# Trunk of attention, windowed pooling and product-key expert layers with final norm

A Trainium2 kernel in raw Bass, and a series of changes to it. Each change is traced through the code, then its result is given.

The kernel runs `windows = depth * NT` windows, one per layer and 128-token tile. Each window has a mix (norm, attention, pooling, output projection, expert search) and a stream of 64 ticks that gathers two expert rows per tick, takes their dot products, applies a GELU weight and accumulates. `streamed` interleaves on each of Tensor, Scalar and Vector the mix of window w with the stream of window w-1, its last head searches running on into the stream of window w: it emits the stream tick and then, through `advance`, every mix piece whose due tick has come. GpSimd gathers rows into a ring of ten and Sync loads weights and tables and stores the output. Buffers are reused (`tmp`, `cand`, `softT` and `normed` all lie in `buf3`), and explicit semaphores with running counts are meant to order every use. The traces take depth to be at least 2, so that the six late ticks of window 1 in `when` do not touch the last window.

## The inputs

The reference program's inputs, by name, type and shape:

~~~text
x: float32 [1, 256, 1024]
mix_norm: float32 [2, 1024]
w_in: float32 [2, 1024, 4096]
w_pool: float32 [2, 4, 128, 256]
pool_scale: float32 [2, 1024]
w_attn_up: float32 [2, 512, 1024]
w_out: float32 [2, 1024, 1024]
ffn_norm: float32 [2, 1024]
peer_wq: float32 [2, 1024, 2048]
peer_keys: float32 [2, 2, 128, 128]
peer_u: float32 [2, 16384, 1024]
peer_v: float32 [2, 16384, 1024]
final_norm: float32 [1024]
~~~

## The kernel

This version passes the check below.

~~~python
from contextlib import ExitStack
import numpy as np
import concourse.bass as bass
from concourse import mybir
F32 = mybir.dt.float32
U32 = mybir.dt.uint32
ALU = mybir.AluOpType
ACT = mybir.ActivationFunctionType
AX = mybir.AxisListType
P = 128
S = 256
NT = S // P
D = 1024
KC = D // P
HEADS, DH = 8, 64
WINDOWS = (2, 4, 8, 16)
NG = len(WINDOWS)
GOUT = D // NG
AW = HEADS * DH
NA = AW // P
PH, NK, TOPK = 8, 128, 16
NHP = 2 * PH
HK = PH * TOPK
EXPERTS = NK * NK
EPS = 1e-6
LOWEST = -3.0e38
MASKED = -1.0e30
BANK = 512
GELU_C = (2.0 / np.pi) ** 0.5
CW = 256
CHUNK = KC * CW
UPW = 512
C_P, C_Q, C_K, C_V, C_GATE = 0, 2, 4, 6, 8
C_UP = C_GATE + 8
C_OUT = C_UP + 2
C_PQ = C_OUT + 4
CHUNKS = C_PQ + 8
W_SLOTS = 4
HEAD_PAIRS = [(hd, hd + 2) for hd in range(HEADS) if hd % 4 < 2]
RING = 10
TICKS = HK // 2
DIAGS = 3
NEVER = 1 << 30
C_ID = 0
C_IOTA = C_ID + P
C_DIST = C_IOTA + TOPK
C_BAND = C_DIST + NT * S
C_END = C_BAND + NT * NG * NT * P
def constants():
    c = np.zeros((P, C_END), np.float32)
    c[:, C_ID:C_ID + P] = np.eye(P, dtype=np.float32)
    c[:, C_IOTA:C_IOTA + TOPK] = np.arange(TOPK)
    dist = c[:, C_DIST:C_BAND].reshape(P, NT, S)
    band = c[:, C_BAND:].reshape(P, NT, NG, NT, P)
    for tile in range(NT):
        q, k = np.arange(P)[:, None] + tile * P, np.arange(S)[None, :]
        dist[:, tile] = np.where(k <= q, k - q, MASKED)
        t, src = np.arange(P) + tile * P, np.arange(S)[:, None]
        for g, w in enumerate(WINDOWS):
            inside = (src <= t) & (src > t - w)
            m = np.where(inside, 1.0 / np.minimum(t + 1, w), 0.0) - (src == t)
            band[:, tile, g] = m.reshape(NT, P, P).transpose(1, 0, 2)
    return c
def weight_chunks(w_in, w_attn_up, w_out, peer_wq):
    depth = w_in.shape[0]
    def cut(w, width):
        k = w.shape[1] // P
        return w.reshape(depth, k, P, -1, width).transpose(0, 3, 2, 1, 4).reshape(depth, -1, P, k * width)
    return np.concatenate([cut(w_in, CW), cut(w_attn_up, UPW), cut(w_out, CW), cut(peer_wq, CW)], axis=1)
def build(nc, consts, chunks, uv, x, mix_norm, w_pool, pool_scale, ffn_norm, peer_keys, final_norm, out):
    depth = mix_norm.shape[0]
    windows = depth * NT
    with ExitStack() as ctx:
        def sb(name, shape, dt=F32):
            return ctx.enter_context(nc.sbuf_tensor(name, shape, dt))
        def sem(name):
            return ctx.enter_context(nc.semaphore(name))
        cst = sb("cst", [P, C_END])
        ident = cst[:, C_ID:C_ID + P]
        iota16 = cst[:, C_IOTA:C_IOTA + TOPK]
        xs = sb("xs", [P, NT * D])
        hn = sb("hn", [P, D])
        tok = sb("tok", [P, D])
        hT = sb("hT", [P, KC, P])
        gains = sb("gains", [2 * KC, P])
        gainT = sb("gainT", [P, 2, KC])
        gffn = sb("gffn", [P, D])
        pscale = sb("pscale", [P, D])
        wpool = sb("wpool", [P, NG, GOUT])
        keys = sb("keys", [P, 2, P])
        keysT = sb("keysT", [P, 2, NK])
        wring = sb("wring", [P, W_SLOTS, CHUNK])
        p_sb = sb("p_sb", [P, NT * AW])
        v_sb = sb("v_sb", [P, NT * AW])
        kT = sb("kT", [P, NA, S])
        qT = sb("qT", [P, NA, P])
        oT = qT
        mT = sb("mT", [P, NG, P])
        stat = sb("stat", [P, 3])
        smax = sb("smax", [P, HEADS])
        ssum = sb("ssum", [P, HEADS])
        srec = sb("srec", [P, HEADS])
        sv = sb("sv", [P, NHP, TOPK])
        si = sb("si", [P, NHP, TOPK], U32)
        sif = sb("sif", [P, 2, TOPK])
        cv = sb("cv", [P, TOPK])
        ci = sb("ci", [P, TOPK], U32)
        cab = sb("cab", [P, 2, TOPK], U32)
        cabf = sb("cabf", [P, 2, TOPK])
        picked = sb("picked", [P, 2, TOPK])
        cmax = sb("cmax", [P, 1])
        gsum = sb("gsum", [P, 1])
        prob = sb("prob", [P, 2, HK])
        expert = sb("expert", [P, 2, HK], U32)
        buf1 = sb("buf1", [P, 2 * D])
        gates = buf1[:, :]
        pqT = buf1[:, :].rearrange("p (a n) -> p a n", a=NHP)
        buf2 = sb("buf2", [P, HEADS * S])
        soft = buf2[:, :].rearrange("p (h n) -> p h n", h=HEADS)
        score = buf2[:, :].rearrange("p (a k) -> p a k", a=NHP)
        buf3 = sb("buf3", [P, HEADS * S])
        softT = buf3[:, :].rearrange("p (h n) -> p h n", h=HEADS)
        tmp = buf3[:, 0:D]
        cand = buf3[:, 0:TOPK * TOPK]
        ring = sb("ring", [P, RING, 2 * D])
        dots = sb("dots", [P, HK])
        half_p = sb("half_p", [P, HK])
        sq = sb("sq", [P, 2])
        arg = sb("arg", [P, 2])
        th = sb("th", [P, 2])
        wgt = sb("wgt", [P, HK])
        diag = sb("diag", [P, DIAGS, P])
        gelu_bias = sb("gelu_bias", [P, 1])
        abank = [ctx.enter_context(nc.psum_tensor(f"abank{i}", [P, BANK], F32)) for i in range(2)]
        vbank = [ctx.enter_context(nc.psum_tensor(f"vbank{i}", [P, BANK], F32)) for i in range(4)]
        ybank = [ctx.enter_context(nc.psum_tensor(f"ybank{i}", [P, BANK], F32)) for i in range(2)]
        row_landed = [sem(f"row_landed{i}") for i in range(RING)]
        w_landed = [sem(f"w_landed{i}") for i in range(W_SLOTS)]
        x_in = [sem(f"x_in{t}") for t in range(NT)]
        ident_in = sem("ident_in")
        tables_in = sem("tables_in")
        heads_in = sem("heads_in")
        wpool_in = sem("wpool_in")
        pscale_in = sem("pscale_in")
        gffn_in = sem("gffn_in")
        out_in = sem("out_in")
        w_used = sem("w_used")
        a_full, a_done = sem("a_full"), sem("a_done")
        v_full, v_done = sem("v_full"), sem("v_done")
        ssq_done = sem("ssq_done")
        rinv_done = sem("rinv_done")
        root_done = sem("root_done")
        hn_done = sem("hn_done")
        smax_done = sem("smax_done")
        exp_done = sem("exp_done")
        srec_done = sem("srec_done")
        soft_done = sem("soft_done")
        merged_done = sem("merged_done")
        x_mixed = sem("x_mixed")
        cmax_done = sem("cmax_done")
        top_exp = sem("top_exp")
        prob_ready = sem("prob_ready")
        expert_ready = sem("expert_ready")
        handed = sem("handed")
        dve_step = sem("dve_step")
        dot_done = sem("dot_done")
        act_step = sem("act_step")
        wgt_done = sem("wgt_done")
        diag_done = sem("diag_done")
        dve_summed = sem("dve_summed")
        pe_summed = sem("pe_summed")
        x_final = sem("x_final")
        normed_done = sem("normed_done")
        bias_set = sem("bias_set")
        def x_of(tile):
            return xs[:, tile * D:(tile + 1) * D]
        def normed(t):
            return buf3[:, t * D:(t + 1) * D]
        def blocks(b):
            return b[:, :].rearrange("p (k n) -> p k n", n=P)
        def when(w, tick):
            late = 6 if w == 1 and tick >= 19 else 0
            return TICKS * (w - 1) + tick + late
        def head_tick(w, h, step):
            if h == 0:
                return when(w, 51 + step)
            return when(w, 54 + 3 * (h - 1) + step) if w else 3 * (h - 1) + step
        def advance(running, tick):
            for mix in running:
                while mix[1] <= tick:
                    mix[1] = next(mix[0], NEVER)
        def streamed(mixes, stream_tick):
            running = [[mix, -NEVER] for mix in mixes]
            advance(running, -1)
            for t in range(windows * TICKS):
                stream_tick(t)
                advance(running, t)
        a_job, v_job, freed = {}, {}, {}
        def tensor_mix(pe, w):
            tile, layer = w % NT, w // NT
            sources = tile + 1
            def claim(kind):
                jobs, bank, done = (a_job, abank, a_done) if kind == "a" else (v_job, vbank, v_done)
                n = len(jobs)
                if n >= len(bank):
                    pe.wait_ge(done, n - len(bank) + 1)
                return bank[n % len(bank)]
            def filled(kind, name, ins):
                jobs, full = (a_job, a_full) if kind == "a" else (v_job, v_full)
                ins.then_inc(full, 1)
                jobs[w, name] = len(jobs) + 1
                return full, jobs[w, name]
            def turn(name, n, src):
                for k in range(0, n, 4):
                    b = claim("a")
                    for j in range(min(4, n - k)):
                        ins = pe.transpose(b[:, j * P:(j + 1) * P], src(k + j), ident)
                    filled("a", f"{name}{k // 4}", ins)
            def weights(c, width=CW):
                n = w * CHUNKS + c
                pe.wait_ge(w_landed[n % W_SLOTS], 16 * (n // W_SLOTS + 1))
                return wring[:, n % W_SLOTS, :].rearrange("p (k n) -> p k n", n=width)
            def through(c, ins):
                ins.then_inc(w_used, 1)
                freed[w * CHUNKS + c] = (w_used, sum(s is w_used for s, _ in freed.values()) + 1)
            def rows_by(c, kind, name, due):
                b = claim(kind)
                for m in range(2):
                    if m:
                        yield due + 1
                    wt = weights(c + m)
                    for k in range(KC):
                        ins = pe.matmul(b[:, m * CW:(m + 1) * CW], hT[:, k, :], wt[:, k, :],
                                        start=(k == 0), stop=(k == KC - 1))
                    if m == 0:
                        through(c, ins)
                freed[w * CHUNKS + c + 1] = filled(kind, name, ins)
            def cols_by(c, name, due):
                b = claim("a")
                for m in range(4):
                    if m == 2:
                        yield due + 1
                    wt = weights(c + m // 2)
                    lo = m % 2 * P
                    for k in range(KC):
                        ins = pe.matmul(b[:, m * P:(m + 1) * P], wt[:, k, lo:lo + P], hT[:, k, :],
                                        start=(k == 0), stop=(k == KC - 1))
                    if m == 1:
                        through(c, ins)
                freed[w * CHUNKS + c + 1] = filled("a", name, ins)
            yield when(w, 3)
            if w == 0:
                pe.wait_ge(ident_in, 16)
            if tile == 0:
                pe.wait_ge(heads_in, 48 * (layer + 1))
                b = claim("a")
                for a in range(2):
                    pe.transpose(b[:, a * P:(a + 1) * P], keys[:, a, :], ident)
                filled("a", "heads", pe.transpose(b[:, 2 * P:2 * P + 2 * KC], gains[:, :],
                                                  ident[0:2 * KC, 0:2 * KC]))
            pe.wait_ge(hn_done, 2 * w + 1)
            turn("h", KC, lambda k: hn[:, k * P:(k + 1) * P])
            yield when(w, 4)
            pe.wait_ge(a_done, a_job[w, "h1"])
            yield from rows_by(C_P, "a", "p", when(w, 4))
            yield when(w, 6)
            yield from cols_by(C_Q, "q", when(w, 6))
            yield when(w, 8)
            yield from cols_by(C_K, "k", when(w, 8))
            yield when(w, 10)
            yield from rows_by(C_V, "a", "v", when(w, 10))
            yield when(w, 12)
            pe.wait_ge(a_done, a_job[w, "k"])
            for n, heads in enumerate(HEAD_PAIRS):
                b = claim("v")
                for m, hd in enumerate(heads):
                    o, c = (hd % 2) * DH, hd // 2
                    ins = pe.matmul(b[:, m * S:m * S + sources * P], qT[o:o + DH, c, :],
                                    kT[o:o + DH, c, 0:sources * P], start=True, stop=True)
                filled("v", f"qk{n}", ins)
            if w == 0:
                pe.wait_ge(tables_in, 16)
            b = claim("a")
            for g in range(NG):
                for s in range(sources):
                    lo = C_BAND + ((tile * NG + g) * NT + s) * P
                    ins = pe.matmul(b[:, g * P:(g + 1) * P], p_sb[:, s * AW + g * P:s * AW + (g + 1) * P],
                                    cst[:, lo:lo + P], start=(s == 0), stop=(s == sources - 1))
            filled("a", "m", ins)
            for n in range(3):
                yield when(w, 13 + 2 * n)
                yield from rows_by(C_GATE + 2 * n, "a", f"gate{n}", when(w, 13 + 2 * n))
            yield when(w, 24)
            pe.wait_ge(a_done, a_job[w, "m"])
            pe.wait_ge(wpool_in, 16 * (layer + 1))
            for g in range(0, NG, 2):
                b = claim("v")
                for m in range(2):
                    ins = pe.matmul(b[:, m * GOUT:(m + 1) * GOUT], mT[:, g + m, :], wpool[:, g + m, :],
                                    start=True, stop=True)
                filled("v", f"pool{g // 2}", ins)
            yield when(w, 25)
            pe.wait_ge(soft_done, HEADS * (w + 1))
            for hd in range(0, HEADS, 2):
                b = claim("a")
                for m in range(2):
                    for s in range(sources):
                        ins = pe.transpose(b[:, m * S + s * P:m * S + (s + 1) * P],
                                           soft[:, hd + m, s * P:(s + 1) * P], ident)
                filled("a", f"soft{hd // 2}", ins)
            yield when(w, 26)
            yield from rows_by(C_GATE + 6, "a", "gate3", when(w, 26))
            yield when(w, 28)
            pe.wait_ge(a_done, a_job[w, "soft3"])
            b = claim("a")
            for hd in range(HEADS):
                o, c = (hd % 2) * DH, hd // 2
                for s in range(sources):
                    ins = pe.matmul(b[o:o + DH, c * P:(c + 1) * P],
                                    v_sb[:, s * AW + hd * DH:s * AW + (hd + 1) * DH],
                                    softT[:, hd, s * P:(s + 1) * P], start=(s == 0), stop=(s == sources - 1))
            filled("a", "o", ins)
            yield when(w, 30)
            pe.wait_ge(a_done, a_job[w, "o"])
            for n in range(2):
                if n:
                    yield when(w, 31)
                wt, b = weights(C_UP + n, UPW), claim("v")
                for c in range(NA):
                    ins = pe.matmul(b[:, :], oT[:, c, :], wt[:, c, :], start=(c == 0), stop=(c == NA - 1))
                freed[w * CHUNKS + C_UP + n] = filled("v", f"up{n}", ins)
            yield when(w, 34)
            pe.wait_ge(merged_done, 2 * (w + 1))
            turn("merged", KC, lambda k: hn[:, k * P:(k + 1) * P])
            yield when(w, 36)
            pe.wait_ge(a_done, a_job[w, "merged1"])
            yield from rows_by(C_OUT, "v", "out0", when(w, 36))
            yield when(w, 38)
            yield from rows_by(C_OUT + 2, "v", "out1", when(w, 38))
            yield when(w, 44)
            pe.wait_ge(hn_done, 2 * w + 2)
            turn("g", KC, lambda k: hn[:, k * P:(k + 1) * P])
            yield when(w, 46)
            pe.wait_ge(a_done, a_job[w, "g1"])
            for n in range(4):
                due = when(w, 46 + 2 * n)
                yield due
                yield from cols_by(C_PQ + 2 * n, f"pq{n}", due)
                pe.wait_ge(a_done, a_job[w, f"pq{n}"])
                b = claim("a")
                for m in range(4):
                    ins = pe.matmul(b[:, m * NK:(m + 1) * NK], pqT[:, 4 * n + m, :], keysT[:, m % 2, :],
                                    start=True, stop=True)
                filled("a", f"score{n}", ins)
        def tensor_tick(pe, t):
            w, n = t // TICKS, t % TICKS
            if n == 0:
                pe.wait_ge(x_final, 2 * w)
            pe.wait_ge(diag_done, t + 1)
            for m in range(2):
                ins = pe.matmul(ybank[m][:, :], diag[:, t % DIAGS, :],
                                ring[:, (2 * t + 1) % RING, D + m * BANK:D + (m + 1) * BANK],
                                start=(n == 0), stop=(n == TICKS - 1))
            ins.then_inc(pe_summed, 1)
        def scalar_mix(act, w):
            tile, layer = w % NT, w // NT
            width = (tile + 1) * P
            def bank(name):
                act.wait_ge(a_full, a_job[w, name])
                return abank[(a_job[w, name] - 1) % len(abank)]
            def copy_out(name, dst, view=blocks, func=ACT.Copy, scale=1.0):
                act.activation(dst, view(bank(name)), func, scale=scale).then_inc(a_done, 1)
            def flat(b):
                return b[:, :]
            def squares(n):
                act.activation(gates[:, 0:D], x_of(tile), ACT.Square, accum_out=stat[:, 0:1]).then_inc(ssq_done, 1)
            def scaled(n):
                act.wait_ge(rinv_done, 2 * w + n + 1)
                act.activation(stat[:, 2:3], stat[:, 1:2], ACT.Sqrt).then_inc(root_done, 1)
                act.wait_ge(root_done, 2 * w + n + 1)
                act.activation(hn[:, :], x_of(tile), ACT.Copy, scale=stat[:, 2:3]).then_inc(hn_done, 1)
            def turned(name, n):
                for half in range(2):
                    b = bank(f"{name}{half}")
                    for j in range(4):
                        k = 4 * half + j
                        ins = act.activation(hT[:, k, :], b[:, j * P:(j + 1) * P], ACT.Copy,
                                             scale=gainT[:, n, k:k + 1])
                    ins.then_inc(a_done, 1)
            def gate(c):
                copy_out(f"gate{c}", gates[:, c * BANK:(c + 1) * BANK], flat, ACT.Tanh, 0.5)
            def top(h):
                act.wait_ge(cmax_done, PH * w + h + 1)
                act.activation(prob[:, w % 2, h * TOPK:(h + 1) * TOPK], cv[:, :], ACT.Exp, bias=cmax[:, 0:1],
                               accum_out=gsum[:, 0:1]).then_inc(top_exp, 1)
            yield when(w, 1)
            if w < NT:
                act.wait_ge(x_in[w], 16)
            else:
                act.wait_ge(x_final, 2 * (w - NT + 1))
            squares(0)
            yield when(w, 2)
            if w > 0:
                act.wait_ge(handed, w)
            scaled(0)
            yield when(w, 3)
            if tile == 0:
                b = bank("heads")
                act.activation(keysT[:, :, :], blocks(b)[:, 0:2, :], ACT.Copy)
                act.activation(gainT[:, :, :], b[:, 2 * P:2 * P + 2 * KC].rearrange("p (n k) -> p n k", n=2),
                               ACT.Copy).then_inc(a_done, 1)
                act.wait_ge(a_done, a_job[w, "heads"])
            turned("h", 0)
            yield when(w, 6)
            copy_out("p", p_sb[:, tile * AW:(tile + 1) * AW], flat)
            yield when(w, 8)
            copy_out("q", qT[:, :, :], scale=DH ** -0.5)
            yield when(w, 10)
            copy_out("k", kT[:, :, tile * P:(tile + 1) * P])
            yield when(w, 12)
            copy_out("v", v_sb[:, tile * AW:(tile + 1) * AW], flat)
            yield when(w, 13)
            copy_out("m", mT[:, :, :])
            for c in range(3):
                yield when(w, 15 + 2 * c)
                gate(c)
            for n, hd in enumerate(hd for heads in HEAD_PAIRS for hd in heads):
                if n % 4 == 0:
                    yield when(w, 21 + n // 4)
                act.wait_ge(smax_done, HEADS * w + n + 1)
                act.activation(soft[:, hd, 0:width], soft[:, hd, 0:width], ACT.Exp, bias=smax[:, hd:hd + 1],
                               accum_out=ssum[:, hd:hd + 1]).then_inc(exp_done, 1)
            yield when(w, 23)
            act.wait_ge(srec_done, w + 1)
            for hd in range(HEADS):
                act.activation(soft[:, hd, 0:width], soft[:, hd, 0:width], ACT.Copy,
                               scale=srec[:, hd:hd + 1]).then_inc(soft_done, 1)
            yield when(w, 25)
            for hd in range(0, HEADS, 2):
                copy_out(f"soft{hd // 2}", softT[:, hd:hd + 2, 0:width],
                         lambda b: b[:, :].rearrange("p (h n) -> p h n", n=S)[:, :, 0:width])
            yield when(w, 28)
            gate(3)
            yield when(w, 29)
            copy_out("o", oT[:, :, :])
            yield when(w, 35)
            for half in range(2):
                copy_out(f"merged{half}", hT[:, 4 * half:4 * half + 4, :], scale=0.5)
            yield when(w, 41)
            act.wait_ge(x_mixed, 2 * (w + 1))
            act.wait_ge(merged_done, 2 * (w + 1))
            squares(1)
            yield when(w, 42)
            scaled(1)
            yield when(w, 45)
            turned("g", 1)
            for n in range(4):
                yield when(w, 47 + 2 * n)
                copy_out(f"pq{n}", pqT[:, 4 * n:4 * n + 4, :])
                copy_out(f"score{n}", score[:, 4 * n:4 * n + 4, :])
                if n == 2:
                    top(0)
            for h in range(1, PH):
                yield head_tick(w, h, 2)
                top(h)
        def scalar_tick(act, t):
            w, n = t // TICKS, t % TICKS
            both = slice(2 * n, 2 * n + 2)
            if n % (TOPK // 2) == 0:
                act.wait_ge(prob_ready, PH * w + n // (TOPK // 2) + 1)
            act.wait_ge(dot_done, 2 * (t + 1))
            act.activation(sq[:, :], dots[:, both], ACT.Square).then_inc(act_step, 1)
            for j in (2 * n, 2 * n + 1):
                ins = act.activation(half_p[:, j:j + 1], dots[:, j:j + 1], ACT.Copy, scale=prob[:, w % 2, j:j + 1])
            act.wait_ge(act_step, 4 * t + 1)
            act.activation(arg[:, :], sq[:, :], ACT.Identity, scale=0.044715 * GELU_C,
                           bias=gelu_bias[:, 0:1]).then_inc(act_step, 1)
            act.wait_ge(act_step, 4 * t + 2)
            for j in range(2):
                ins = act.activation(th[:, j:j + 1], arg[:, j:j + 1], ACT.Tanh, scale=dots[:, 2 * n + j:2 * n + j + 1])
            ins.then_inc(act_step, 1)
            act.wait_ge(act_step, 4 * t + 3)
            for j, done in ((1, act_step), (0, wgt_done)):
                at = slice(2 * n + j, 2 * n + j + 1)
                act.activation(wgt[:, at], th[:, j:j + 1], ACT.Identity, scale=half_p[:, at],
                               bias=half_p[:, at]).then_inc(done, 1)
            act.wait_ge(act_step, 4 * t + 4)
            if t >= DIAGS:
                act.wait_ge(pe_summed, t - DIAGS + 1)
            act.activation(diag[:, t % DIAGS, :], ident, ACT.Copy,
                           scale=wgt[:, 2 * n + 1:2 * n + 2]).then_inc(diag_done, 1)
        steps = [0]
        def step(ins):
            ins.then_inc(dve_step, 1)
            steps[0] += 1
        def settle(dve):
            dve.wait_ge(dve_step, steps[0])
        def inverse_mean(dve, m):
            dve.wait_ge(ssq_done, m + 1)
            step(dve.tensor_scalar(stat[:, 1:2], stat[:, 0:1], 1.0 / D, EPS, ALU.mult, ALU.add))
            settle(dve)
            dve.reciprocal(stat[:, 1:2], stat[:, 1:2]).then_inc(rinv_done, 1)
        def vector_mix(dve, w):
            tile, layer = w % NT, w // NT
            width = (tile + 1) * P
            def bank(name):
                dve.wait_ge(v_full, v_job[w, name])
                return vbank[(v_job[w, name] - 1) % len(vbank)]
            def search(vals, idxs, data, each):
                for lo in (0, 8):
                    if lo:
                        for r in each:
                            step(dve.match_replace(data(r), vals(r)[:, 0:8], data(r), LOWEST))
                        settle(dve)
                    for r in each:
                        step(dve.max(vals(r)[:, lo:lo + 8], data(r)))
                    settle(dve)
                    for r in each:
                        step(dve.max_index(idxs(r)[:, lo:lo + 8], vals(r)[:, lo:lo + 8], data(r)))
                    settle(dve)
            def key_search(h):
                dve.wait_ge(a_done, a_job[w, f"score{h // 2}"])
                search(lambda r: sv[:, r, :], lambda r: si[:, r, :], lambda r: score[:, r, :],
                       range(2 * h, 2 * h + 2))
            def sum_search(h):
                sums = cand.rearrange("p (i j) -> p i j", i=TOPK)
                step(dve.tensor_tensor(sums, sv[:, 2 * h, :].unsqueeze(2).to_broadcast([P, TOPK, TOPK]),
                                       sv[:, 2 * h + 1, :].unsqueeze(1).to_broadcast([P, TOPK, TOPK]), ALU.add))
                step(dve.tensor_copy(sif[:, :, :], si[:, 2 * h:2 * h + 2, :]))
                settle(dve)
                if PH * w + h:
                    dve.wait_ge(top_exp, PH * w + h)
                search(lambda r: cv[:, :], lambda r: ci[:, :], lambda r: cand, range(1))
                dve.tensor_scalar(cmax[:, :], cv[:, 0:1], -1.0, None, ALU.mult).then_inc(cmax_done, 1)
                step(dve.tensor_scalar(cab[:, 0, :], ci[:, :], 4, None, ALU.logical_shift_right))
                step(dve.tensor_scalar(cab[:, 1, :], ci[:, :], TOPK - 1, None, ALU.bitwise_and))
                settle(dve)
                step(dve.tensor_copy(cabf[:, :, :], cab[:, :, :]))
                settle(dve)
            def pick(h):
                hot = cand.rearrange("p (k i) -> p k i", i=TOPK)
                for a in range(2):
                    step(dve.tensor_tensor(hot, cabf[:, a, :].unsqueeze(2).to_broadcast([P, TOPK, TOPK]),
                                           iota16.unsqueeze(1).to_broadcast([P, TOPK, TOPK]), ALU.is_equal))
                    settle(dve)
                    step(dve.tensor_tensor(hot, hot, sif[:, a, :].unsqueeze(1).to_broadcast([P, TOPK, TOPK]),
                                           ALU.mult))
                    settle(dve)
                    step(dve.tensor_reduce(picked[:, a, :], hot, AX.X, ALU.add))
                    settle(dve)
                step(dve.scalar_tensor_tensor(out=picked[:, 0, :], in0=picked[:, 0, :], scalar=float(NK),
                                              in1=picked[:, 1, :], op0=ALU.mult, op1=ALU.add))
                settle(dve)
                dve.tensor_scalar(expert[:, w % 2, h * TOPK:(h + 1) * TOPK], picked[:, 0, :],
                                  float(layer * EXPERTS), None, ALU.add).then_inc(expert_ready, 1)
            def weigh_heads(h):
                mine = prob[:, w % 2, h * TOPK:(h + 1) * TOPK]
                dve.wait_ge(top_exp, PH * w + h + 1)
                step(dve.reciprocal(gsum[:, :], gsum[:, :]))
                settle(dve)
                dve.tensor_scalar(mine, mine, gsum[:, 0:1], 0.5, ALU.mult, ALU.mult).then_inc(prob_ready, 1)
            yield when(w, 2)
            inverse_mean(dve, 2 * w)
            if w == 0:
                dve.wait_ge(tables_in, 16)
            for n, heads in enumerate(HEAD_PAIRS):
                if n % 2 == 0:
                    yield when(w, 20 + n // 2)
                b = bank(f"qk{n}")
                for m, hd in enumerate(heads):
                    slope = 2.0 ** (-8.0 * (hd + 1) / HEADS)
                    ins = dve.scalar_tensor_tensor(
                        out=soft[:, hd, 0:width], in0=cst[:, C_DIST + tile * S:C_DIST + tile * S + width],
                        scalar=slope, in1=b[:, m * S:m * S + width], op0=ALU.mult, op1=ALU.add)
                ins.then_inc(v_done, 1)
                dve.wait_ge(v_done, v_job[w, f"qk{n}"])
                for hd in heads:
                    dve.tensor_reduce(smax[:, hd:hd + 1], soft[:, hd, 0:width], AX.X, ALU.max,
                                      negate=True).then_inc(smax_done, 1)
            yield when(w, 23)
            dve.wait_ge(exp_done, HEADS * (w + 1))
            dve.reciprocal(srec[:, :], ssum[:, :]).then_inc(srec_done, 1)
            yield when(w, 26)
            dve.wait_ge(pscale_in, 16 * (layer + 1))
            for n in range(2):
                cols = slice(n * BANK, (n + 1) * BANK)
                dve.tensor_tensor(hn[:, cols], bank(f"pool{n}")[:, :], pscale[:, cols],
                                  ALU.mult).then_inc(v_done, 1)
            dve.wait_ge(v_done, v_job[w, "pool1"])
            dve.wait_ge(a_done, a_job[w, "gate1"])
            step(dve.scalar_tensor_tensor(out=hn[:, :], in0=gates[:, 0:D], scalar=1.0, in1=hn[:, :],
                                          op0=ALU.add, op1=ALU.mult))
            yield when(w, 32)
            dve.wait_ge(a_done, a_job[w, "gate3"])
            for n in range(2):
                cols = slice(n * BANK, (n + 1) * BANK)
                dve.scalar_tensor_tensor(out=tmp[:, cols], in0=gates[:, D + n * BANK:D + (n + 1) * BANK], scalar=1.0,
                                         in1=bank(f"up{n}")[:, :], op0=ALU.add, op1=ALU.mult).then_inc(v_done, 1)
                settle(dve)
                dve.wait_ge(v_done, v_job[w, f"up{n}"])
                dve.tensor_tensor(hn[:, cols], hn[:, cols], tmp[:, cols], ALU.add).then_inc(merged_done, 1)
            yield when(w, 40)
            for n in range(2):
                part = x_of(tile)[:, n * BANK:(n + 1) * BANK]
                dve.tensor_tensor(part, part, bank(f"out{n}")[:, :], ALU.add).then_inc(x_mixed, 1)
            dve.wait_ge(x_mixed, 2 * (w + 1))
            dve.sem_inc(v_done, 2)
            yield when(w, 42)
            inverse_mean(dve, 2 * w + 1)
            for h in range(PH):
                yield head_tick(w, h, 0)
                key_search(h)
                yield head_tick(w, h, 1)
                sum_search(h)
                yield head_tick(w, h, 2)
                pick(h)
                weigh_heads(h)
        def hand_over(dve, w):
            dve.wait_ge(hn_done, 2 * w + 2)
            dve.wait_ge(gffn_in, 16 * (w // NT + 1))
            dve.tensor_tensor(tok[:, :], hn[:, :], gffn[:, :], ALU.mult).then_inc(handed, 1)
            dve.wait_ge(handed, w + 1)
        def dot(dve, g):
            at = g % HK
            dve.wait_ge(row_landed[g % RING], 16 * (g // RING + 1))
            dve.scalar_tensor_tensor(out=ring[:, g % RING, 0:D], in0=ring[:, g % RING, 0:D], scalar=1.0,
                                     in1=tok[:, :], op0=ALU.mult, op1=ALU.mult,
                                     accum_out=dots[:, at:at + 1]).then_inc(dot_done, 1)
        def weighted(dve, t):
            w, n = t // TICKS, t % TICKS
            dve.wait_ge(wgt_done, t + 1)
            if n:
                dve.wait_ge(dve_summed, t)
            else:
                dve.wait_ge(x_mixed, 2 * (w + 1))
            total = x_of(w % NT)
            dve.scalar_tensor_tensor(out=total, in0=ring[:, 2 * t % RING, D:2 * D], scalar=wgt[:, 2 * n:2 * n + 1],
                                     in1=total, op0=ALU.mult, op1=ALU.add).then_inc(dve_summed, 1)
        def close(dve, w):
            dve.wait_ge(dve_summed, TICKS * (w + 1))
            dve.wait_ge(pe_summed, TICKS * (w + 1))
            for m in range(2):
                part = x_of(w % NT)[:, m * BANK:(m + 1) * BANK]
                dve.tensor_tensor(part, part, ybank[m][:, :], ALU.add).then_inc(x_final, 1)
        def vector_tick(dve, t):
            w, n = t // TICKS, t % TICKS
            if n == 0:
                hand_over(dve, w)
            dot(dve, 2 * t)
            if t:
                weighted(dve, t - 1)
            dot(dve, 2 * t + 1)
            if n == 0 and w:
                close(dve, w - 1)
        def final_scalar(act, tile):
            w = windows - NT + tile
            act.wait_ge(x_final, 2 * (w + 1))
            act.activation(gates[:, 0:D], x_of(tile), ACT.Square, accum_out=stat[:, 0:1]).then_inc(ssq_done, 1)
            yield TICKS * (windows - 1) + 18
            act.wait_ge(rinv_done, 2 * windows + tile + 1)
            act.activation(stat[:, 2:3], stat[:, 1:2], ACT.Sqrt).then_inc(root_done, 1)
        def final_vector(dve, tile):
            inverse_mean(dve, 2 * windows + tile)
            yield TICKS * (windows - 1) + 19
            dve.wait_ge(root_done, 2 * windows + tile + 1)
            dve.wait_ge(gffn_in, 16 * (depth + 1))
            dve.scalar_tensor_tensor(out=normed(tile), in0=x_of(tile), scalar=stat[:, 2:3], in1=gffn[:, :],
                                     op0=ALU.mult, op1=ALU.mult).then_inc(normed_done, 1)
        def first_final(part, due):
            yield due
            yield from part
        with nc.Block(no_gpsimd_drain=True) as block:
            @block.tensor
            def _(pe):
                streamed([tensor_mix(pe, w) for w in range(windows)], lambda t: tensor_tick(pe, t))
            @block.scalar
            def _(act):
                act.wait_ge(bias_set, 1)
                streamed([scalar_mix(act, w) for w in range(windows)]
                         + [first_final(final_scalar(act, 0), TICKS * (windows - 1) + 16)],
                         lambda t: scalar_tick(act, t))
                for _ in final_scalar(act, 1):
                    pass
            @block.vector
            def _(dve):
                dve.memset(gelu_bias[:, :], GELU_C).then_inc(bias_set, 1)
                streamed([vector_mix(dve, w) for w in range(windows)]
                         + [first_final(final_vector(dve, 0), TICKS * (windows - 1) + 17)],
                         lambda t: vector_tick(dve, t))
                weighted(dve, windows * TICKS - 1)
                close(dve, windows - 1)
                for _ in final_vector(dve, 1):
                    pass
            @block.gpsimd
            def _(pool):
                for g in range(windows * HK):
                    w, at = g // HK, g % HK
                    if at % TOPK == 0:
                        pool.wait_ge(expert_ready, PH * w + at // TOPK + 1)
                    if g >= RING and g % 2 == 0:
                        pool.wait_ge(dve_summed, (g - RING) // 2 + 1)
                    elif g >= RING:
                        pool.wait_ge(pe_summed, (g - RING) // 2 + 1)
                    pool.indirect_dma_start(
                        ring[:, g % RING, :], None, uv,
                        bass.IndirectOffsetOnAxis(ap=expert[:, w % 2, at:at + 1], axis=0)
                    ).then_inc(row_landed[g % RING], 16)
            @block.sync
            def _(sp):
                def chunk(w, c):
                    n = w * CHUNKS + c
                    if n >= W_SLOTS:
                        sp.wait_ge(*freed[n - W_SLOTS])
                    sp.dma_start(wring[:, n % W_SLOTS, :], chunks[w // NT, c, :, :]).then_inc(w_landed[n % W_SLOTS], 16)
                def heads(layer):
                    for n, g in enumerate((mix_norm, ffn_norm)):
                        sp.dma_start(gains[n * KC:(n + 1) * KC, :],
                                     g[layer, :].rearrange("(k p) -> k p", p=P)).then_inc(heads_in, 16)
                    sp.dma_start(keys[:, :, :], peer_keys[layer].rearrange("a n d -> n a d")).then_inc(heads_in, 16)
                def everywhere(dst, row, signal):
                    sp.dma_start(dst[:, :], row.to_broadcast([P, D])).then_inc(signal, 16)
                sp.dma_start(x_of(0), x[0, 0:P, :]).then_inc(x_in[0], 16)
                sp.dma_start(cst[:, 0:C_DIST], consts[:, 0:C_DIST]).then_inc(ident_in, 16)
                for w in range(windows):
                    tile, layer = w % NT, w // NT
                    if tile == 0:
                        if layer:
                            sp.wait_ge(a_full, a_job[w - NT, "heads"])
                        heads(layer)
                    for c in range(CHUNKS):
                        chunk(w, c)
                        if w == 0 and c == C_Q:
                            sp.dma_start(cst[:, C_DIST:], consts[:, C_DIST:]).then_inc(tables_in, 16)
                        if tile == 0 and c == C_GATE:
                            if layer:
                                sp.wait_ge(v_full, v_job[w - 1, "pool1"])
                                sp.wait_ge(v_done, v_job[w - 1, "pool1"])
                            sp.dma_start(wpool[:, :, :], w_pool[layer].rearrange("g c o -> c g o")
                                         ).then_inc(wpool_in, 16)
                            everywhere(pscale, pool_scale[layer:layer + 1, :], pscale_in)
                        if tile == 0 and c == C_UP:
                            if layer:
                                sp.wait_ge(handed, NT * layer)
                            everywhere(gffn, ffn_norm[layer:layer + 1, :], gffn_in)
                        if w == 0 and c == C_PQ:
                            sp.dma_start(x_of(1), x[0, P:, :]).then_inc(x_in[1], 16)
                sp.wait_ge(handed, windows)
                everywhere(gffn, final_norm.unsqueeze(0), gffn_in)
                for t in range(NT):
                    sp.wait_ge(normed_done, t + 1)
                    sp.dma_start(out[0, t * P:(t + 1) * P, :], normed(t)).then_inc(out_in, 16)
                sp.wait_ge(out_in, 16 * NT)
def kernel(**inputs):
    import concourse.bacc as bacc
    from concourse.bass_utils import run_bass_kernel_spmd
    nc = bacc.Bacc("TRN2", target_bir_lowering=False, num_devices=1)
    a = {n: np.asarray(v) for n, v in inputs.items()}
    laid = {
        "consts": constants(),
        "chunks": weight_chunks(a["w_in"], a["w_attn_up"], a["w_out"], a["peer_wq"]),
        "uv": np.concatenate([a["peer_u"], a["peer_v"]], axis=2).reshape(-1, 2 * D),
        **{n: a[n] for n in ("x", "mix_norm", "w_pool", "pool_scale", "ffn_norm", "peer_keys", "final_norm")},
    }
    arrays, args = {}, []
    for name, v in laid.items():
        v = np.ascontiguousarray(v)
        arrays[f"in_{name}"] = v
        args.append(nc.dram_tensor(f"in_{name}", v.shape, mybir.dt.from_np(v.dtype), kind="ExternalInput").ap())
    out = nc.dram_tensor("trunk_out", (1, S, D), F32, kind="ExternalOutput").ap()
    build(nc, *args, out)
    r = run_bass_kernel_spmd(nc, [arrays], core_ids=[0])
    return r.results[0]["trunk_out"]
~~~

## The check

Each version is built for the chip and then run in the instruction-level simulator with its race detector on. The run must end, and the outputs must be finite and agree with the reference within bounds. A version can fail by a data race (a PSUM bank conflict among them), a semaphore race, a deadlock, NaN or inf, wrong values, a read of memory that it has not written, or a refusal by the build. The simulator fills memory that was never written with NaN and refuses most reads of bytes that still belong to an earlier tile.

## Change 1, to the kernel above

~~~diff
--- before.py
+++ after.py
@@ -171,7 +171,6 @@
         pe_summed = sem("pe_summed")
         x_final = sem("x_final")
         normed_done = sem("normed_done")
-        bias_set = sem("bias_set")
         def x_of(tile):
             return xs[:, tile * D:(tile + 1) * D]
         def normed(t):
@@ -656,12 +655,12 @@
             w = windows - NT + tile
             act.wait_ge(x_final, 2 * (w + 1))
             act.activation(gates[:, 0:D], x_of(tile), ACT.Square, accum_out=stat[:, 0:1]).then_inc(ssq_done, 1)
-            yield TICKS * (windows - 1) + 18
+            yield TICKS * (windows - 1) + 4
             act.wait_ge(rinv_done, 2 * windows + tile + 1)
             act.activation(stat[:, 2:3], stat[:, 1:2], ACT.Sqrt).then_inc(root_done, 1)
         def final_vector(dve, tile):
             inverse_mean(dve, 2 * windows + tile)
-            yield TICKS * (windows - 1) + 19
+            yield TICKS * (windows - 1) + 5
             dve.wait_ge(root_done, 2 * windows + tile + 1)
             dve.wait_ge(gffn_in, 16 * (depth + 1))
             dve.scalar_tensor_tensor(out=normed(tile), in0=x_of(tile), scalar=stat[:, 2:3], in1=gffn[:, :],
@@ -675,17 +674,17 @@
                 streamed([tensor_mix(pe, w) for w in range(windows)], lambda t: tensor_tick(pe, t))
             @block.scalar
             def _(act):
-                act.wait_ge(bias_set, 1)
                 streamed([scalar_mix(act, w) for w in range(windows)]
-                         + [first_final(final_scalar(act, 0), TICKS * (windows - 1) + 16)],
+                         + [first_final(final_scalar(act, 0), TICKS * (windows - 1) + 2)],
                          lambda t: scalar_tick(act, t))
                 for _ in final_scalar(act, 1):
                     pass
             @block.vector
             def _(dve):
-                dve.memset(gelu_bias[:, :], GELU_C).then_inc(bias_set, 1)
+                dve.memset(gelu_bias[:, :], GELU_C).then_inc(prob_ready, 0) if False else step(
+                    dve.memset(gelu_bias[:, :], GELU_C))
                 streamed([vector_mix(dve, w) for w in range(windows)]
-                         + [first_final(final_vector(dve, 0), TICKS * (windows - 1) + 17)],
+                         + [first_final(final_vector(dve, 0), TICKS * (windows - 1) + 3)],
                          lambda t: vector_tick(dve, t))
                 weighted(dve, windows * TICKS - 1)
                 close(dve, windows - 1)
~~~

The final norm of tile 0 moves fourteen ticks earlier on both engines, and the `gelu_bias` memset is counted on `dve_step`, with `bias_set` removed. Two things are to be checked: whether `normed(0)` stays untouched by `cand` writes in `buf3` until its output DMA has read it, and whether the memset is ordered before Scalar's first read of `gelu_bias`.

Call `TICKS * (windows - 1)` T. At T+5 Vector runs `key_search(6)` of the last window, then writes `normed(0)`, which is `buf3[:, 0:D]`, and raises `normed_done`. `head_tick(w, 6, 1)` is T+6 and `head_tick(w, 7, 1)` is T+9, so two `sum_search` calls still write `cand`, the first 256 of those columns. Before T+6's write Vector waits on `row_landed`, on `wgt_done` and on `dve_summed` at T+5, which `weighted` reached before `normed(0)` was issued. Only Sync waits on `normed_done`. The Trainium skill's VectorE page says the drain between Vector instructions is no data-visibility fence, so the two writes of `buf3` are unordered.

The same `tensor_tensor` has no wait on `out_in`, so the later output DMA may read candidate sums. The pair of writes is a race whatever that DMA does.

The memset makes `dve_step` 1, and the first `inverse_mean` settles at 2 before raising `rinv_done`. Scalar awaits that in `scaled(0)`, ahead of `scalar_tick(0)`. The second place holds; the first is a race.

Verdict: it fails with a data race.

Result: the version failed with a data race.

~~~text
RaceCondition: Single-core race (core 0)
WRITE(buf3) without proper synchronization with prior op WRITE(buf3) which is DVE instruction #1667, but this WRITE is only synchronized with DVE instructions through #1666.
Prior Instruction I-10554 : DVE TensorScalarPtr wait:S[gffn_in]>=48 out=[dt.float32@buf3_set:[[2048, 128], [1, 1024]]] in=[dt.float32@xs_set:[[2048, 128], [1, 1024]], dt.float32@stat_set+2:[[3, 128], [1, 1]], dt.float32@gffn_set:[[1024, 128], [1, 1024]]] op0=AluOpType.mult reverse0=False op1=AluOpType.mult reverse1=False apply_transpose=False is_tensor_scalar_addr=False is_scalar_tensor_tensor=True is_tensor_tensor_scan=False negate_second_output=False  update:S[normed_done]++1
[cut]
~~~

## Change 2, to the kernel above

~~~diff
--- before.py
+++ after.py
@@ -171,7 +171,6 @@
         pe_summed = sem("pe_summed")
         x_final = sem("x_final")
         normed_done = sem("normed_done")
-        bias_set = sem("bias_set")
         def x_of(tile):
             return xs[:, tile * D:(tile + 1) * D]
         def normed(t):
@@ -656,7 +655,7 @@
             w = windows - NT + tile
             act.wait_ge(x_final, 2 * (w + 1))
             act.activation(gates[:, 0:D], x_of(tile), ACT.Square, accum_out=stat[:, 0:1]).then_inc(ssq_done, 1)
-            yield TICKS * (windows - 1) + 18
+            yield TICKS * (windows - 1) + 4
             act.wait_ge(rinv_done, 2 * windows + tile + 1)
             act.activation(stat[:, 2:3], stat[:, 1:2], ACT.Sqrt).then_inc(root_done, 1)
         def final_vector(dve, tile):
@@ -675,17 +674,17 @@
                 streamed([tensor_mix(pe, w) for w in range(windows)], lambda t: tensor_tick(pe, t))
             @block.scalar
             def _(act):
-                act.wait_ge(bias_set, 1)
                 streamed([scalar_mix(act, w) for w in range(windows)]
-                         + [first_final(final_scalar(act, 0), TICKS * (windows - 1) + 16)],
+                         + [first_final(final_scalar(act, 0), TICKS * (windows - 1) + 2)],
                          lambda t: scalar_tick(act, t))
                 for _ in final_scalar(act, 1):
                     pass
             @block.vector
             def _(dve):
-                dve.memset(gelu_bias[:, :], GELU_C).then_inc(bias_set, 1)
+                dve.memset(gelu_bias[:, :], GELU_C).then_inc(prob_ready, 0) if False else step(
+                    dve.memset(gelu_bias[:, :], GELU_C))
                 streamed([vector_mix(dve, w) for w in range(windows)]
-                         + [first_final(final_vector(dve, 0), TICKS * (windows - 1) + 17)],
+                         + [first_final(final_vector(dve, 0), TICKS * (windows - 1) + 3)],
                          lambda t: vector_tick(dve, t))
                 weighted(dve, windows * TICKS - 1)
                 close(dve, windows - 1)
~~~

Tile 0's final square, `inverse_mean` and root move to ticks 2, 3 and 4, the write of `normed(0)` stays at 19, and `dve_step` replaces `bias_set` for the memset. Two things are to be checked: whether the `gelu_bias` memset is ordered before `scalar_tick` reads it, and whether the `ssq_done` and `rinv_done` waits are each met without later work from the waiting engine.

The conditional on `False` evaluates only its `step(...)` arm, so the memset takes `dve_step` to 1. The `tensor_scalar` in `inverse_mean(dve, 0)` takes it to 2, and `settle(dve)` waits for 2 before the reciprocal raises `rinv_done`. Scalar's `scaled(0)` of window 0, due at tick -62, waits for `rinv_done` at 1, and `scalar_tick(0)`, the first reader of `gelu_bias`, follows it. The memset is ordered.

Call `TICKS * (windows - 1)` T. At T+3 Vector awaits `ssq_done` at 2 * windows + 1, having issued 2(T+4) dots. Scalar's Square follows `scalar_tick(T+2)`, which needs 2(T+3), and needs `x_final` at 2(windows - 1), raised in `vector_tick(T)`. At T+4 Scalar awaits `rinv_done`, which Vector raises at T+3 with no Scalar work later than that Square. Neither wait needs later work from its own engine.

`normed(0)` is written at T+19, after `pick(7)` settles its `cand` writes at T+10. `stat[:, 2:3]` survives until then, since the tile 1 root waits for the final `close`. The Square's output `gates[:, 0:D]` overlaps `pqT` in `buf1`, but Scalar's own copy of `score3` at T-11 has already waited for the last matmul that reads `pqT`.

Verdict: it passes the check.

Result: the version passed the check.

## Change 3, on top of change 2

~~~diff
--- before.py
+++ after.py
@@ -655,12 +655,12 @@
             w = windows - NT + tile
             act.wait_ge(x_final, 2 * (w + 1))
             act.activation(gates[:, 0:D], x_of(tile), ACT.Square, accum_out=stat[:, 0:1]).then_inc(ssq_done, 1)
-            yield TICKS * (windows - 1) + 4
+            yield TICKS * (windows - 1) + 18
             act.wait_ge(rinv_done, 2 * windows + tile + 1)
             act.activation(stat[:, 2:3], stat[:, 1:2], ACT.Sqrt).then_inc(root_done, 1)
         def final_vector(dve, tile):
             inverse_mean(dve, 2 * windows + tile)
-            yield TICKS * (windows - 1) + 19
+            yield TICKS * (windows - 1) + 5
             dve.wait_ge(root_done, 2 * windows + tile + 1)
             dve.wait_ge(gffn_in, 16 * (depth + 1))
             dve.scalar_tensor_tensor(out=normed(tile), in0=x_of(tile), scalar=stat[:, 2:3], in1=gffn[:, :],
~~~

In the tile 0 final norm, Scalar's root goes back to tick 18 and Vector's write of `normed(0)` moves from tick 19 to 5. Two things are to be checked: whether Scalar can signal the `root_done` that `final_vector` awaits without dots Vector issues after that wait, and whether no `cand` write in `buf3` follows `normed(0)` before its output DMA reads it.

With T for `TICKS * (windows - 1)`, Vector meets `dve.wait_ge(root_done, 2 * windows + tile + 1)` in the `advance` after `vector_tick(T+5)`, with 2(T+6) dots issued. The mixes raise `root_done` twice per window, to 2 * windows, so the missing increment is Scalar's Sqrt for tile 0. That Sqrt is due at T+18 and stands behind `scalar_tick(T+6)`, whose `act.wait_ge(dot_done, 2 * (t + 1))` asks for 2(T+7). The two dots short of that count are in `vector_tick(T+6)`, after Vector's wait on the same in-order queue. Vector waits for the root, the root waits for Scalar's tick, and the tick waits for Vector's dots: the circle is closed.

In `buf3`, `normed(0)` covers columns 0 to 1023 and `cand` columns 0 to 255. `sum_search(6)` is due at T+6 and `sum_search(7)` at T+9, both after the write of `normed(0)` and neither waiting on `normed_done` or `out_in`. That place is faulty as well, but Vector stops at the `root_done` wait in front of `normed(0)`, so the deadlock comes first.

Verdict: it deadlocks.

Result: the version deadlocked.

~~~text
DeadlockException: Deadlock detected!
simulate(): machine quiescent with 48 timeline(s) still parked — deadlock:
  core 0 I-10553: parked on SemWait { wait: SyncWait { sync_type: semaphore, id: 130, ant_name: Some("root_done"), wait_mode: sem_ge_imm, wait_value: Some(9), wait_reg: None }, receive_overhead_ns: 11 }
  core 0 I-12705: parked on SemWait { wait: SyncWait { sync_type: semaphore, id: 148, ant_name: Some("dve_summed"), wait_mode: sem_ge_imm, wait_value: Some(198), wait_reg: None }, receive_overhead_ns: 8 }
  core 0 I-13402: parked on SemWait { wait: SyncWait { sync_type: semaphore, id: 151, ant_name: Some("normed_done"), wait_mode: sem_ge_imm, wait_value: Some(1), wait_reg: None }, receive_overhead_ns: 0 }
[cut]
~~~
